# A change to a kernel

A Trainium2 kernel in raw Bass. Each change is traced through the code before it is run; then its result is given, and at the end why.

## The inputs

From the reference program:

~~~python
D_MODEL = 1024
BATCH = 1
SEQ = 256
DEPTH = 2
HEAD_DIM = 64
N_HEADS_A = 8
N_HEADS_B = 8
N_KV_B = 2
GQA_GROUP = N_HEADS_B // N_KV_B
DILATED_BRANCHES = ((128, 1), (512, 4), (2048, 16))
SWA_WINDOW = 128
BLK = 128
ROPE_THETA = 10000.0
D_FF = 3584
N_EXPERTS = 8
TOP_K = 2
RMS_EPS = 1e-5
WIDTH_A = N_HEADS_A * HEAD_DIM
WIDTH_B = N_HEADS_B * HEAD_DIM
KV_WIDTH_B = N_KV_B * HEAD_DIM
MIX_WIDTH = WIDTH_A + WIDTH_B
IN_SIZES = (WIDTH_A, WIDTH_A, WIDTH_A, WIDTH_B, KV_WIDTH_B, KV_WIDTH_B)
IN_WIDTH = sum(IN_SIZES)
IN_SPLITS = tuple(int(c) for c in np.cumsum(IN_SIZES)[:-1])
N_DENSE = (DEPTH + 1) // 2
N_MOE = DEPTH // 2
DEPTH_2 = 1
CTX_LEN = 256
GRID_W = 64
N_HEADS = 8
D_ATTN = N_HEADS * 2 * HEAD_DIM
D_HYENA = D_MODEL
SHORT_CONV = 3
FILTER_EMB = 33
FILTER_ORDER = 64
DECAY_TARGET = 1e-2
FAST_DECAY_PCT = 0.3
SLOW_DECAY_PCT = 1.5
D_FF_2 = 2816
Q_BLOCK = 128
N_MOD = 9
N_PROJ = 3 * D_HYENA + 3 * D_ATTN + 2 * D_MODEL
EPS = 1e-6
_drawn_inputs = setup_inputs
def setup_inputs(seed=0):
    out = dict(first_inputs(seed))
    for name, value in second_inputs(seed + 1).items():
        if name != "x":
            out[name + "_2"] = value
    return out
def setup_inputs(seed=0):
    import zlib
    import numpy as np
    out = dict(_drawn_inputs(seed))
    spreads = {}
    factors = {'mix_norm_a': 3.757,
     'mix_norm_b': 3.913,
     'sinks': 4.783,
     'ffn_norm': 3.191,
     'final_norm': 2.795,
     'b_ada_2': 3.733,
     'norm_g_2': 4.8,
     'hy_conv_b_2': 36.881,
     'filt_b1_2': 4.479,
     'filt_b2_2': 4.377,
     'filt_b3_2': 3.135,
     'filt_freq_2': 8.0,
     'lambda_k1_2': 24.632,
     'subln_g_2': 64.0,
     'lambda_q2_2': 3.835,
     'lambda_k2_2': 6.613}
    for name, (base, spread) in spreads.items():
        noise = np.random.default_rng([zlib.crc32(name.encode()), seed]).standard_normal(out[name].shape)
        drawn = base * np.exp(spread * noise) if base else spread * noise
        out[name] = jnp.asarray(drawn.astype(out[name].dtype))
    for name, factor in factors.items():
        out[name] = (out[name] * factor).astype(out[name].dtype)
    return out
~~~

## The kernel

This version passes the check below. Parts that the changes do not touch are left out, as marked.

~~~python
import math
from contextlib import ExitStack
import numpy as np
import concourse.bass as bass
from concourse import mybir
F32 = mybir.dt.float32
F32R = mybir.dt.float32r
I32 = mybir.dt.int32
U32 = mybir.dt.uint32
ALU = mybir.AluOpType
ACT = mybir.ActivationFunctionType
X = mybir.AxisListType.X
P = 128
SEQ = 256
D = 1024
KC = D // P
# ... lines 17 to 19 left out
FF = 3584
# ... lines 21 to 23 left out
BW = 512
FB = 256
NB1 = FF // FB
NB2 = FF2 // FB
NADA = 9 * D // BW
SCALE = HD ** -0.5
# ... lines 30 to 64 left out
    half = HD // 2
# ... lines 66 to 95 left out
        at, cols, off = {}, [], 0
# ... lines 97 to 103 left out
def build(nc, t, out, AT1, N1, AT2, N2):
    ctx = ExitStack()
    with ctx:
# ... lines 107 to 112 left out
        with nc.sbuf_tensor("hTR", [P, KC, SEQ], F32R) as hTR:
            pass
        hT = sb("hT", [P, KC, SEQ])
        with nc.sbuf_tensor("hcTR", [P, KC, SEQ], F32R) as hcTR:
            pass
        hcT = sb("hcT", [P, KC, SEQ])
        with nc.sbuf_tensor("xnR", [P, TILES, D], F32R) as xnR:
            pass
        xn = sb("xn", [P, TILES, D])
        with nc.sbuf_tensor("ringL", [P, 2, KC, BW], F32R) as ringL:
            pass
        ringA = sb("ringA", [P, 2, KC, BW])
        with nc.sbuf_tensor("ringH", [P, 2, KC // 2, BW], F32R) as ringH:
# ... lines 126 to 159 left out
        with nc.sbuf_tensor("arena", [P, AR_N], F32) as arena:
            pass
        with nc.sbuf_tensor("arenaR", [P, AR_N], F32R) as arenaR:
            pass
        with nc.sbuf_tensor("xs", [P, 2, KC, SEQ], F32R) as xs:
# ... lines 165 to 167 left out
        xgs = sb("xgs", [P, 2, KC, P], F32R)
        As = sb("As", [P, 2, 2, KC // 2, BW], F32R)
# ... lines 170 to 183 left out
        S = [ar(3584, 4, 384), ar(5120, 4, 384)]
# ... lines 185 to 189 left out
        def high(name, n, h):
            if name[:2] == "in":
                return As[:, n % 2, h, :, :]
            if name[:3] == "out" and n == 0:
                return As[:, 1, h, :, :]
            return Bh[:, h, :, :] if n == 1 and name in ("out0", "out1", "wo") else ringH[:, h, :, :]
# ... lines 196 to 229 left out
        split_u = [arenaR[:, o:o + 2048].rearrange("p (k n) -> p k n", k=KC) for o in (H0, H0 + 2048)]
        split_h = [hcTR, hTR]
# ... lines 232 to 246 left out
        ps = ctx.enter_context(nc.psum_tensor("ps", [P, 8, 512], F32))
# ... lines 248 to 267 left out
        pn_std, pn_xn, pn_tp, pn_hi, pn_lo = (sem(n) for n in ("pn_std", "pn_xn", "pn_tp", "pn_hi", "pn_lo"))
        nrm_std, nrm_xn, nt_tp, nt_act, nt_dve = (sem(n) for n in ("nrm_std", "nrm_xn", "nt_tp", "nt_act", "nt_dve"))
        pj_act, pj_dve = sem("pj_act"), sem("pj_dve")
        silu_done, h_ready, tp_done, hdT_ready, down_done, acc_free = (sem(n) for n in ("silu_done", "h_ready", "tp_done", "hdT_ready", "down_done", "acc_free"))
        A_high, A_split = sem("A_high"), sem("A_split")
        B_high, B_low = sem("B_high"), sem("B_low")
        hd_high = sem("hd_high")
        xs_high, xs_split, xr_high, xr_split, xg_high, xg_split = (sem(n) for n in ("xs_high", "xs_split", "xr_high", "xr_split", "xg_high", "xg_split"))
# ... lines 276 to 291 left out
        xh_high, xh_low, z_first, i_lin, u_high, u_split = (sem(n) for n in ("xh_high", "xh_low", "z_first", "i_lin", "u_high", "u_split"))
        o_scaled, ot_tp, ot_hi, ot_lo = (sem(n) for n in ("o_scaled", "ot_tp", "ot_hi", "ot_lo"))
# ... lines 294 to 297 left out
        A_LANDED, TILES_THROUGH, landed, through = [], [], [[0, 0], [0, 0]], 0
# ... lines 299 to 307 left out
        def proj(name, nb, tiles=2, by="both", split=False):
# ... lines 309 to 312 left out
            ja += {"both": nb * tiles // 2, "act": nb * tiles}.get(by, 0)
            jd += {"both": nb * tiles // 2, "dve": nb * tiles}.get(by, 0)
        def ffn(name, nb, times=1, loads=2):
# ... lines 316 to 329 left out
        ADA = {}
# ... lines 331 to 355 left out
        LATE_BANK = {("q2", 0): 0, ("q2", 1): 2, ("kv2", 0): 2, ("kv2", 1): 4, ("kv2", 2): 0, ("kv2", 3): 2, ("hyo", 0): 6, ("hyo", 1): 4}
# ... lines 357 to 362 left out
        PN, at = {}, dict(std=0, xn=0, tp=0, hi=0, lo=0)
        for nm in ("attn0", "mix0", "ffn0", "attn1", "mix1", "ffn1", "ff0x", "ff1"):
            mixed, plain = nm[:3] == "mix", nm in ("ffn1", "ff0x")
            PN[nm] = dict(at, mixed=mixed, plain=plain)
            for key, add_ in (("std", 2), ("xn", 4 if mixed else 2), ("tp", 4), ("hi", 2 if plain else 4), ("lo", 2 if plain else 4)):
                at[key] += add_
        def tokens(nm):
            return x_tok if nm == "ff0x" else xn[:, :, :]
        def rows_at(nm, tt, hf):
            return 2 * hf + tt if PN[nm]["mixed"] else 2 * tt + hf
        def rows_bank(nm, tt, hf):
            return 4 + 2 * hf + tt if PN[nm]["mixed"] else 2 + hf if nm == "ff0x" else 2 * tt + hf
        COL_OF = {m: j for j, m in enumerate((0, 1, 3, 4, 6, 7))}
        GATE_OF = {2: ((0, 0), (1, 1)), 5: ((2, 0),), 8: ((3, 0),)}
        UNITS = [1 if n // 2 in COL_OF else len(GATE_OF[n // 2]) for n in range(NADA)]
        def units_before(n):
# ... lines 379 to 385 left out
        def pairs(eng, nb, first=0, straight=False):
            lo, hi = first // 2, nb // 2
# ... lines 388 to 399 left out
        def blocks(eng, nb, body, head=1):
# ... lines 401 to 413 left out
        def ffn_count(p, T, e, i, u, tt, back=0):
            return e * (2 * p["nb"]) + i * 4 + (2 * u + (tt + 1) * (2 // T) - 2 * back + p["s"])
        def thru(p, T, e, i, u, tt, back=0):
# ... lines 417 to 436 left out
        def _(sp):
# ... lines 438 to 445 left out
            def load_A(a, n, w, width=BW, first=0):
                v = w2d(w)
                for h in range(2):
                    if a >= 2:
                        half_free(a, h)
                    sl = slice(4 * h, 4 * h + 4)
# ... lines 452 to 458 left out
            def load_ffn(p, wg, wu, wd, e=0, ring=None, also=None):
                nb = p["nb"]
                vd = wd.rearrange("(k p) n -> p k n", p=P)
                def A(n, i, u):
                    a0 = p["a"] + u
                    for h in range(2):
                        if isinstance(i, int) and i == 0 and a0 - 2 not in SPLIT:
                            half_free(a0, h)
                        else:
                            sp.wait_ge(A_split, e * (2 * nb) + i * 4 + (2 * (p["q"] + u) - 3 + h))
                        sl = slice(4 * h, 4 * h + 4)
                        sp.dma_start(ringA[:, a0 % 2, sl, 0:FB], w2d(wg)[:, sl, bass.ds(n * FB, FB)]).then_inc(A_full[a0 % 2][h], 16)
                        sp.dma_start(ringA[:, a0 % 2, sl, FB:BW], w2d(wu)[:, sl, bass.ds(n * FB, FB)]).then_inc(A_full[a0 % 2][h], 16)
# ... lines 472 to 500 left out
            def load_experts(p, wg, wu, wd):
                nb = p["nb"]
                def A(e, i, u):
                    a0 = p["a"] + u
                    for h in range(2):
                        if isinstance(e, int) and e == 0 and isinstance(i, int) and i == 0:
                            half_free(a0, h)
                        else:
                            sp.wait_ge(A_split, e * (2 * nb) + i * 4 + (2 * (p["q"] + u) - 3 + h))
                        sl = slice(4 * h, 4 * h + 4)
                        sp.dma_start(ringA[:, a0 % 2, sl, :], w2d((wg, wu)[u](e))[:, sl, bass.ds(i * BW, BW)]).then_inc(A_full[a0 % 2][h], 16)
# ... lines 512 to 551 left out
            rows = [("attn_norm", 16), ("ffn_norm", 16), ("mix_norm_a", 8), ("mix_norm_b", 8), ("norm_g_2", 48),
# ... lines 553 to 592 left out
            sp.wait_ge(x_ready, XR["ff0x"])
# ... lines 594 to 617 left out
            load_ffn(ph["ff1"], t["w_ff_in_2"][D:2 * D, 0:FF2], t["w_ff_in_2"][D:2 * D, FF2:2 * FF2], t["w_ff_out_2"][FF2:2 * FF2, :], ring=(tile_done, last))
# ... lines 619 to 623 left out
            sp.wait_ge(out_done, 64)
        @block.tensor
# ... lines 626 to 631 stand in the diff
            def norm(c):
                for k in range(KC):
# ... lines 634 to 646 left out
            def turn_rows(nm, tt, hf):
                p = PN[nm]
                pe.wait_ge(pn_xn, p["xn"] + (2 * hf + tt if p["mixed"] else tt) + 1)
# ... lines 650 to 655 stand in the diff
                nb, T = p["nb"], p["tiles"]
                if p["ja"]:
                    pe.wait_ge(pj_act, p["ja"])
                    pe.wait_ge(pj_dve, p["jd"])
                for n in range(nb):
                    a0 = p["a"] + n
                    cols = FB if nb % 2 and n == nb - 1 else BW
                    for tt in range(T):
# ... lines 664 to 676 stand in the diff
                            if h == 0:
                                after(n, tt)
                        m.then_inc(tile_done, 1)
            def project(p, lhs, bank=lambda u, tt: 4 + 2 * u + tt, last_cols=BW, between=None):
                nb, T = p["nb"], p["tiles"]
# ... lines 682 to 684 left out
                for n, i, u in pairs(pe, nb, straight=not p["ja"]):
                    a0 = p["a"] + u
                    cols = last_cols if nb % 2 and isinstance(n, int) and n == nb - 1 else BW
                    for tt in range(T):
                        if not (isinstance(n, int) and n < 2):
                            pe.wait_ge(*emptied(p, i - 1, u, tt))
                        for k in range(KC):
                            if tt == 0 and k % 4 == 0:
                                pe.wait_ge(A_full[a0 % 2][k // 4], i * 16 + A_LANDED[a0])
# ... lines 694 to 699 left out
            def feed(p, lhs, T, e=0, ready=None, xsm=None, after=None, head=1, leads=True, drains=True, rows=None, turns_free=None, halves=False):
                nb = p["nb"]
# ... lines 702 to 712 stand in the diff
                            elif tt == 0:
                                for hf in range(2):
                                    turn_rows(rows, 1, hf)
                            else:
                                m.then_inc(A_lo_free, 1)
                def gu(i, u, h):
                    early = rows and isinstance(i, int) and i == 0 and u == 1 and h == 0
                    a_ = e * (2 * nb) + i * 4 + (2 * (p["q"] + u) + h + 1)
                    for tt in range(T):
                        bank = tt if T == 2 else u
                        if h == 0:
# ... lines 724 to 735 stand in the diff
                            m.then_inc(tile_done, 2 // T)
                    if h == 0:
                        m.then_inc(A_lo_free, 1)
                def turn(i, u):
                    for tt in range(T):
                        pe.wait_ge(h_ready, ffn_count(p, T, e, i, u, tt))
                        v = ffn_count(p, T, e, i, u, tt, 1)
                        if started(v):
                            pe.wait_ge(hdT_ready, v)
                        for q in range(2):
                            m = tr(ps[:, 2 + tt, q * P:(q + 1) * P], hh[:, tt if T == 2 else u, q * P:(q + 1) * P], ident)
# ... lines 747 to 758 stand in the diff
                def down(i, u, tts=range(T), weights=None):
                    first = isinstance(i, int) and i == 0 and u == 0
                    for tt in tts:
# ... lines 762 to 772 stand in the diff
                                           start=first and q == 0 and n == 0, stop=q == 1 and n == 2, skip_group_check=True)
                        m.then_inc(down_done, 2 // T)
                def body(i, u, last):
                    lead = leads and isinstance(i, int) and i == 0 and u == 0
                    prev = (i, 0) if u else (i - 1, 1)
                    if lead and rows:
# ... lines 779 to 793 left out
                    if after and isinstance(i, int):
# ... lines 795 to 801 stand in the diff
                        full, half = ffn_count(moe, 2, e, i - 1, 1, 1), ffn_count(moe, 2, e, i, 0, tt, 1)
                        if T == 2 and u == 0 and started(half):
                            pe.wait_ge(hdT_ready, half)
# ... lines 805 to 816 stand in the diff
                    m.then_inc(A_lo_free, 1)
            def turn_part(e, i, u, T, bank=2, follows=True):
                for tt in range(T):
                    pe.wait_ge(h_ready, ffn_count(moe, T, e, i, 1, tt))
                    v = ffn_count(moe, T, e, i, u, tt, 1)
                    if follows and started(v):
                        pe.wait_ge(hdT_ready, v)
# ... lines 824 to 827 left out
            def turn_pair(e, i):
                pe.wait_ge(h_ready, ffn_count(moe, 1, e, i, 1, 0))
                v = ffn_count(moe, 1, e, i, 0, 0, 1)
                if started(v):
                    pe.wait_ge(hdT_ready, v)
# ... lines 833 to 835 left out
            def down_part(e, i, u, T, weights=None, qs=range(2)):
                first = isinstance(i, int) and i == 0 and u == 0
# ... lines 838 to 848 stand in the diff
                    if 1 in qs:
                        m.then_inc(down_done, 2 // T)
# ... lines 851 to 857 stand in the diff
                            down_part(e, i, part, 2)
                blocks(pe, NB1, body)
# ... lines 860 to 876 left out
            def expert(e):
                first, final = isinstance(e, int) and e == 0, isinstance(e, int) and e == NE - 1
                def after(n):
                    if n == NB1 - 2 and not final:
# ... lines 881 to 890 stand in the diff
                        turn_part(e, i, 1, 1, 3, False)
                        down_part(e, i - 1, u, 1, qs=(1,))
                        down_part(e, i, 0, 1, down_home(moe, moe["b"]))
# ... lines 894 to 896 left out
                    if isinstance(i, int):
                        after(2 * i + u)
                blocks(pe, NB1, body, 2)
            def spread_row(n, bank=1):
# ... lines 901 to 909 left out
                else:
                    for q, (g, who) in enumerate(GATE_OF[m]):
                        pe.wait_ge(spread_copied, units_before(n) + q if bank == 1 else units_before(16))
                        mm(ps[:, bank if bank == 1 else bank + q, :], k1("pick")[:, who * P:(who + 1) * P], arow[:, n % 2, :], start=True, stop=True).then_inc(spread, 1)
            def modulation(n, bank=1):
# ... lines 915 to 918 left out
                a0 = ADA[n][0]
                for k in range(KC):
                    if k % 4 == 0:
                        pe.wait_ge(A_full[a0 % 2][k // 4], A_LANDED[a0])
# ... lines 923 to 927 left out
            def heads(l):
# ... lines 929 to 933 left out
                def turn_heads(c):
# ... lines 935 to 938 left out
                    for tt in range(TILES):
                        rows = qkv[:, tt, c * P:(c + 1) * P] if c < 8 else qkv[:, tt, 1536 + (c - 8) * P:1536 + (c - 7) * P] if c < 12 else kdup[:, tt, (c - 12) * P:(c - 11) * P]
# ... lines 941 to 1089 left out
            def context_tile(q):
                p, tt = ph["kvc"], q % 2
                a0 = p["a"] + q // 2
                if q >= 2:
                    pe.wait_ge(pj_act, p["ja"] + q - 1)
                for k in range(KC):
                    if tt == 0 and k % 4 == 0:
                        pe.wait_ge(A_full[a0 % 2][k // 4], A_LANDED[a0])
# ... lines 1098 to 1101 left out
            def filter_layer(j):
# ... lines 1103 to 1106 left out
                mm(ps[0:64, 2, 0:SEQ], flt[0:kk, 64 * j:64 * j + 64], rhs, start=True, stop=True).then_inc(f_mm, 1)
# ... lines 1108 to 1130 left out
            pe.wait_ge(acc_free, ph["ff1"]["f"])
# ... lines 1132 to 1139 left out
            for q in range(8):
# ... lines 1141 to 1146 left out
                for tt in range(TILES):
                    last = mm(ps[:, 4 + q % 4, :], dft[:, tt, fc * P:(fc + 1) * P], src[tt][:, half * 512:(half + 1) * 512],
                              start=tt == 0, stop=tt == TILES - 1)
                last.then_inc(k_mm, 1)
            pe.wait_ge(f_h, 4)
            for c in range(KC):
# ... lines 1153 to 1166 stand in the diff
                        last = tr(ps[:, 2 * (2 - half) + tt, c * P:(c + 1) * P], folds[half][:, c, tt * P:(tt + 1) * P], ident)
                    last.then_inc(ut_tp, 1)
            fwd = k2("fwd").rearrange("p (c f) -> p c f", c=4)
            p = ph["z"]
            for n in range(6):
# ... lines 1172 to 1187 stand in the diff
                        elif j == 3:
# ... lines 1189 to 1193 left out
            def spectrum(half):
# ... lines 1195 to 1197 left out
                for fc, part in enumerate((0, 1, 1, 0)):
                    last = mm(ps[:, 4 + fc, :], fwd[:, fc, :], utok[:, part, half * 512:(half + 1) * 512], start=True, stop=True)
                last.then_inc(u_mm, 1)
            def inverse(c):
# ... lines 1202 to 1217 stand in the diff
                        m.then_inc(A_lo_free, 1)
            spectrum(0)
            late("q2", 0, 0, split_h)
            pe.wait_ge(folded, 2)
            turn_u(1)
            late("q2", 0, 1, split_h)
            late("q2", 1, 0, split_h)
# ... lines 1225 to 1234 left out
            late("kv2", 0, 1, split_h)
            for n in range(1, 4):
                for h in range(2):
                    late("kv2", n, h, split_h)
# ... lines 1239 to 1246 stand in the diff
                c = 2 * (i % 4)
                if i == 4 or i == 8:
# ... lines 1249 to 1259 left out
            def scores(n):
# ... lines 1261 to 1263 left out
                for m in range(2):
                    last = mm(ps[:, 4 + 2 * (n % 2) + m, :], qT2[HD * m:HD * m + HD, h, tt * P:(tt + 1) * P], kT2[HD * m:HD * m + HD, h, :], start=True, stop=True)
                last.then_inc(s2_mm, 1)
            def gates_part(n):
                p, tile, half = ph["gt2"], n // 2, n % 2
                tt, bank = tile % 2, 1 + 2 * (tile % 2)
# ... lines 1270 to 1276 stand in the diff
                elif tt == TILES - 1:
# ... lines 1278 to 1306 left out
                turn_out(O2, 0, hf)
# ... lines 1308 to 1318 stand in the diff
                            m.then_inc(A_lo_free, 1)
                    if n == 1 and h == 0:
                        pe.wait_ge(y_mixed, 2)
                        turn_out(YH, 4, 0)
# ... lines 1323 to 1334 stand in the diff
                    m.then_inc(A_lo_free, 1)
# ... lines 1336 to 1338 left out
            for hf in range(2):
                turn_rows("ff1", 0, hf)
            feed(ph["ff1"], split_stream, 2, rows="ff1", halves=True)
        @block.gpsimd
        def _(pool):
# ... lines 1344 to 1368 left out
            pool.wait_ge(pn_xn, PN["ffn1"]["xn"] + 2)
# ... lines 1370 to 1378 left out
            for e in range(NE):
                pool.wait_ge(acc_free, ph["moe"]["f"] + e + 1)
# ... lines 1381 to 1385 left out
            pool.wait_ge(pn_lo, PN["ff0x"]["lo"] + 2)
            for w, (gain, bias, rows_, fac) in enumerate(((1, 2, (0, 1), 0.5), (3, 5, (2,), 1.0), (5, 8, (3,), 0.5))):
                pool.dma_start(vec_row, t["b_ada_2"][bias * D:(bias + 1) * D].partition_broadcast(P)).then_inc(gain_in, 16)
# ... lines 1389 to 1399 left out
        def _(act):
# ... lines 1401 to 1431 left out
            def tile_stats(nm, tt, src, wait, cols=None, j=None):
# ... lines 1433 to 1435 left out
                sl = slice(0, D) if cols is None else cols
# ... lines 1437 to 1439 left out
            def rows_high(nm, tt, hf, scale):
                p = PN[nm]
                act.wait_ge(pn_tp, p["tp"] + rows_at(nm, tt, hf) + 1)
                for j in range(4):
                    k = 4 * hf + j
                    dst = hT[:, k, tt * P:(tt + 1) * P] if p["plain"] else xs[:, 0, k, tt * P:(tt + 1) * P]
                    last = A(dst, ps[:, rows_bank(nm, tt, hf), j * P:(j + 1) * P], ACT.Copy, scale=scale(k))
                last.then_inc(pn_hi, 1)
            def late_high(p, n, h):
                a0 = p["a"] + n
# ... lines 1450 to 1458 left out
                nb, T = p["nb"], p["tiles"]
# ... lines 1460 to 1471 left out
                    act.wait_ge(tile_done, e * (2 * p["nb"]) + i * 4 + TILES_THROUGH[p["a"] + u - 1])
# ... lines 1473 to 1629 left out
                        act.wait_ge(tile_done, e * (2 * NB1) + nxt[0] * 4 + TILES_THROUGH[ph["moe"]["a"] - 1])
# ... lines 1631 to 1832 left out
                        tile_stats("ff0x", tt, x, [(x_ready, XR["final"])])
# ... lines 1834 to 1942 left out
            def weigh(n):
# ... lines 1944 to 1946 left out
                for m in range(2):
                    last = A(E2[:, n % 2, m, :], ps[:, 4 + 2 * (n % 2) + m, :], ACT.Exp, bias=small[:, 400 + 2 * (n % 2) + m:401 + 2 * (n % 2) + m],
                             scale=SCALE, accum_out=small[:, 404 + 2 * (n % 2) + m:405 + 2 * (n % 2) + m])
# ... lines 1950 to 1974 left out
            A(small[:, 432:448], small[:, 416:432], ACT.Sqrt, scale=1.0 / P, bias=epsc[1e-6]).then_inc(sl_std, 1)
            late_high(ph["dao"], 0, 1)
            def out_high(at, hf, **kw):
                for tt in range(TILES):
                    act.wait_ge(ot_tp, at + 2 * hf + tt + 1)
                    A(hcTR[:, 4 * hf:4 * hf + 4, tt * P:(tt + 1) * P], ps[:, 2 * hf + tt, :].rearrange("p (k n) -> p k n", k=4), ACT.Copy, **kw).then_inc(ot_hi, 1)
# ... lines 1981 to 2001 left out
            def mixed_root(tt):
# ... lines 2003 to 2005 left out
                A(std[:, tt:tt + 1], ss[:, 2 + tt:3 + tt], ACT.Sqrt, bias=std[:, 2 + tt:3 + tt], scale=1.0 / D).then_inc(wo_std, 1)
            scale, shift = mod_cols(2, 0)
            def split_rows(tt):
                sl = slice(tt * P, (tt + 1) * P)
                act.wait_ge(pn_tp, PN["ff1"]["tp"] + 2 * tt + 2)
                for j in range(4):
                    last = A(hT[:, 4 + j, sl], ps[:, 2 * tt + 1, j * P:(j + 1) * P], ACT.Identity, scale=scale(4 + j), bias=shift(4 + j))
                ch.done(last)
                act.wait_ge(pn_plain, tt + 1)
                for hf in range(2):
                    A(xs[:, 0, 4 * hf:4 * hf + 4, sl], hT[:, 4 * hf:4 * hf + 4, sl], ACT.Copy).then_inc(pn_hi, 1)
            mixed_first(0)
            A_parts(ph["ff1"], 0, 0, 0, 0, fresh=True)
            mixed_root(0)
            mixed_first(1)
            tile_stats("ff1", 0, x, [(x_mixed, 1)])
# ... lines 2022 to 2025 left out
            tile_stats("ff1", 1, x, [(x_mixed, 2)])
# ... lines 2027 to 2031 left out
            for tt in range(TILES):
# ... lines 2033 to 2036 left out
                act.wait_ge(down_done, ph["ff1"]["s"] + 2 * NB2 - 1 + tt)
                A(fnrow[:, 0:BW], ps[:, 5 + 2 * tt, :], ACT.Square, accum_out=ss[:, 2 + tt:3 + tt]).then_inc(squared, 1)
                act.wait_ge(squared, 2 * TILES + 2 * tt + 2)
                A(std[:, tt:tt + 1], ss[:, 2 + tt:3 + tt], ACT.Sqrt, bias=std[:, 2 + tt:3 + tt], scale=1.0 / D).then_inc(fin_std, 1)
        @block.vector
        def _(dve):
# ... lines 2043 to 2059 left out
            def chunks(c, scale, dst, bias=None, parts=None):
                for k in range(1, KC, 2):
                    dve.wait_ge(nt_tp, 8 * c + k + 1)
                    if bias is None:
                        V.tensor_scalar(dst[:, k, :], ps[:, norm_bank(k), 0:SEQ], scale(k), None, ALU.mult).then_inc(nt_dve, 1)
                    else:
                        V.tensor_scalar(dst[:, k, :], ps[:, norm_bank(k), 0:SEQ], scale(k), bias(k), ALU.mult, ALU.add).then_inc(nt_dve, 1)
                    if parts is not None and k % 4 == 3:
                        x_low(dst, parts, k // 4, xs_high, xs_split)
            def x_low(src, done, h, high, split):
                dve.wait_ge(high, 2 * done + h + 1)
# ... lines 2071 to 2077 left out
            def rows_low(nm, tt, hf, scale):
# ... lines 2079 to 2083 left out
                for j in range(4):
                    k = 4 * hf + j
                    sl = slice(tt * P, (tt + 1) * P)
# ... lines 2087 to 2092 left out
            def weight_low(p, n, h):
                a0 = p["a"] + n
                cols = FB if p["nb"] % 2 and n == p["nb"] - 1 else BW
# ... lines 2096 to 2098 left out
            def copy_out(p, dst, last_cols=BW, bank=lambda u, tt: 4 + 2 * u + tt):
                nb, T = p["nb"], p["tiles"]
                for n, i, u in pairs(dve, nb, straight=True):
                    cols = last_cols if nb % 2 and n == nb - 1 else BW
# ... lines 2103 to 2570 left out
                        last = V.tensor_scalar(hT[:, 4 + j, tt * P:(tt + 1) * P], ps[:, 3, j * P:(j + 1) * P], m["scale"](4 + j), m["bias"](4 + j), ALU.mult, ALU.add)
# ... lines 2572 to 2581 left out
                        tile_scale("ff0x", tt, x, tt + 1)
# ... lines 2583 to 2786 left out
            def out_low(at, hf, gain=None):
                for tt in range(TILES):
                    dve.wait_ge(ot_hi, at + 2 * hf + tt + 1)
                    dst = (slice(None), slice(4 * hf, 4 * hf + 4), slice(tt * P, (tt + 1) * P))
                    src = ps[:, 2 * hf + tt, :].rearrange("p (k n) -> p k n", k=4)
                    if gain is None:
                        V.tensor_tensor(hTR[dst], src, f32(hcTR[dst]), ALU.subtract).then_inc(ot_lo, 1)
                    else:
                        V.scalar_tensor_tensor(hTR[dst], src, gain, f32(hcTR[dst]), ALU.mult, ALU.subtract).then_inc(ot_lo, 1)
# ... lines 2796 to 2831 left out
            cols = mod_cols(2, 0)
            def plain_rows(tt):
                dve.wait_ge(pn_tp, PN["ff1"]["tp"] + 2 * tt + 1)
                for j in range(4):
                    last = V.tensor_scalar(hT[:, j, tt * P:(tt + 1) * P], ps[:, 2 * tt, j * P:(j + 1) * P], cols["scale"](j), cols["bias"](j), ALU.mult, ALU.add)
                last.then_inc(pn_plain, 1)
            def split_rows(tt):
                for hf in range(2):
                    dve.wait_ge(pn_hi, PN["ff1"]["hi"] + 2 * tt + hf + 1)
                    part = (slice(None), slice(4 * hf, 4 * hf + 4), slice(tt * P, (tt + 1) * P))
                    V.tensor_tensor(xs[:, 1, 4 * hf:4 * hf + 4, tt * P:(tt + 1) * P], hT[part], f32(xs[:, 0, 4 * hf:4 * hf + 4, tt * P:(tt + 1) * P]), ALU.subtract).then_inc(pn_lo, 1)
# ... lines 2843 to 2847 left out
            tile_scale("ff1", 0, x, 1)
# ... lines 2849 to 2853 left out
            tile_scale("ff1", 1, x, 2)
# ... lines 2855 to 2890 left out
~~~

## The check

Each version is built for the chip and then run in the instruction-level simulator with its race detector on. The run must end, and the outputs must be finite and agree with the reference within bounds. A version can fail by a data race, a semaphore race, a deadlock, NaN or inf, wrong values, a read of memory that it has not written, or a refusal by the build. The simulator fills memory that was never written with NaN and refuses most reads of bytes that still belong to an earlier tile.

## Change 1, to the kernel above

~~~diff
--- before.py
+++ after.py
@@ -626,6 +626,7 @@
         def _(pe):
             mm = nc.tensor.matmul
             tr = nc.tensor.transpose
+            LOW_ROWS_LAST, LOW_WEIGHTS_LAST = ((0, 0), (0, 1), (1, 0)), ((0, 0), (1, 0), (0, 1))
             def idle_products(n):
                 for _ in range(n):
                     mm(ps[:, 0, :], ident, c1[:, 0:BW], start=True, stop=True)
@@ -650,6 +651,8 @@
                 for j in range(4):
                     last = tr(ps[:, rows_bank(nm, tt, hf), j * P:(j + 1) * P], tokens(nm)[:, tt, (4 * hf + j) * P:(4 * hf + j + 1) * P], ident)
                 last.then_inc(pn_tp, 1)
+            def rows_high(nm, tt, hf):
+                pe.wait_ge(pn_hi, PN[nm]["hi"] + rows_at(nm, tt, hf) + 1)
             def rows_split(nm, tt, hf):
                 pe.wait_ge(pn_lo, PN[nm]["lo"] + rows_at(nm, tt, hf) + 1)
             def project_split(p, nm, after):
@@ -664,13 +667,17 @@
                         if n >= 2:
                             pe.wait_ge(*emptied(p, n // 2 - 1, n % 2, tt))
                         for h in range(2):
-                            if tt == 0:
-                                pe.wait_ge(A_split, 2 * (p["q"] + n) + h + 1)
-                            if n == 0:
-                                rows_split(nm, tt, h)
-                            for k in range(4 * h, 4 * h + 4):
-                                hi, lo = high(p["name"], n, h)[:, k % 4, 0:cols], ringL[:, a0 % 2, k, 0:cols]
-                                for m_, (l, w) in enumerate(((0, hi), (0, lo), (1, hi))):
+                            for m_, (l, r) in enumerate(LOW_WEIGHTS_LAST if n else LOW_ROWS_LAST):
+                                if m_ == 0 and tt == 0:
+                                    pe.wait_ge(A_high, 2 * (p["q"] + n) + h + 1)
+                                if m_ == 0 and n == 0:
+                                    (rows_split if PN[nm]["mixed"] else rows_high)(nm, tt, h)
+                                if r and tt == 0:
+                                    pe.wait_ge(A_split, 2 * (p["q"] + n) + h + 1)
+                                if l and n == 0:
+                                    rows_split(nm, tt, h)
+                                for k in range(4 * h, 4 * h + 4):
+                                    w = ringL[:, a0 % 2, k, 0:cols] if r else high(p["name"], n, h)[:, k % 4, 0:cols]
                                     m = mm(ps[:, 4 + 2 * (n % 2) + tt, 0:cols], xs[:, l, k, tt * P:(tt + 1) * P], w, start=k == 0 and m_ == 0, stop=k == KC - 1 and m_ == 2)
                             if tt == T - 1 and h == 0:
                                 m.then_inc(A_lo_free, 1)
@@ -702,11 +709,16 @@
                 def gu_rows():
                     for tt in range(T):
                         for h in range(2):
-                            if tt == 0:
-                                pe.wait_ge(A_split, 2 * p["q"] + h + 1)
-                            rows_split(rows, tt, h)
-                            for k in range(4 * h, 4 * h + 4):
-                                for n, (l, r) in enumerate(((0, 0), (0, 1), (1, 0))):
+                            for n, (l, r) in enumerate(LOW_ROWS_LAST):
+                                if n == 0:
+                                    if tt == 0:
+                                        pe.wait_ge(A_high, 2 * p["q"] + h + 1)
+                                    rows_high(rows, tt, h)
+                                if r and tt == 0:
+                                    pe.wait_ge(A_split, 2 * p["q"] + h + 1)
+                                if l:
+                                    rows_split(rows, tt, h)
+                                for k in range(4 * h, 4 * h + 4):
                                     m = mm(ps[:, tt, :], lhs(l, tt, k), As[:, h, r, k % 4, :], start=k == 0 and n == 0, stop=k == KC - 1 and n == 2)
                             if h == 1:
                                 m.then_inc(tile_done, 1)
@@ -724,12 +736,17 @@
                             v = ffn_count(p, T, e, i, u, tt, 3 - T)
                             if started(v):
                                 pe.wait_ge(h_ready, v)
-                        if tt == 0:
-                            pe.wait_ge(A_split, a_)
-                            if isinstance(i, int) and i == 0 and u == 0:
+                        fresh = tt == 0 and isinstance(i, int) and i == 0 and u == 0
+                        for n, (l, r) in enumerate(LOW_ROWS_LAST if fresh else LOW_WEIGHTS_LAST):
+                            if n == 0 and tt == 0:
+                                pe.wait_ge(A_high, a_)
+                            if n == 0 and fresh:
+                                pe.wait_ge(xs_high, ready + h)
+                            if r and tt == 0:
+                                pe.wait_ge(A_split, a_)
+                            if l and fresh:
                                 pe.wait_ge(xsm, ready + h)
-                        for k in range(4 * h, 4 * h + 4):
-                            for n, (l, r) in enumerate(((0, 0), (0, 1), (1, 0))):
+                            for k in range(4 * h, 4 * h + 4):
                                 w = Bs[:, k // 2, r, k % 2 * BW:(k % 2 + 1) * BW] if early else As[:, h, r, k % 4, :]
                                 m = mm(ps[:, bank, :], lhs(l, tt, k), w, start=k == 0 and n == 0, stop=k == KC - 1 and n == 2)
                         if h == 1:
@@ -747,12 +764,16 @@
                         m.then_inc(tp_done, 2 // T)
                 def down_halves(i, u, weights):
                     for tt in range(T):
-                        pe.wait_ge(hdT_ready, ffn_count(p, T, e, i, u, tt))
+                        pe.wait_ge(hd_high, ffn_count(p, T, e, i, u, tt))
                         if tt == 0:
-                            pe.wait_ge(B_low, e * nb + i * 2 + (p["b"] + u + 1))
+                            pe.wait_ge(B_high, e * nb + i * 2 + (p["b"] + u + 1))
                         for half in range(2):
-                            for q in range(2):
-                                for n, (l, r) in enumerate(((0, 0), (0, 1), (1, 0))):
+                            for n, (l, r) in enumerate(LOW_ROWS_LAST):
+                                if r and tt == 0:
+                                    pe.wait_ge(B_low, e * nb + i * 2 + (p["b"] + u + 1))
+                                if l:
+                                    pe.wait_ge(hdT_ready, ffn_count(p, T, e, i, u, tt))
+                                for q in range(2):
                                     m = mm(ps[:, 4 + 2 * tt + half, :], hds[:, tt, l, q, :], weights[r][:, q, half * 512:(half + 1) * 512],
                                            start=False, stop=q == 1 and n == 2, skip_group_check=True)
                             m.then_inc(down_done if half else acc_half, 1)
@@ -762,11 +783,15 @@
                         buf = tt if T == 2 else u
                         if first and tt == 0 and (p["f"] or not isinstance(e, int)):
                             pe.wait_ge(acc_free, e + p["f"])
-                        pe.wait_ge(hdT_ready, ffn_count(p, T, e, i, u, tt))
+                        pe.wait_ge(hd_high, ffn_count(p, T, e, i, u, tt))
                         if tt == 0:
-                            pe.wait_ge(B_low, e * nb + i * 2 + (p["b"] + u + 1))
-                        for q in range(2):
-                            for n, (l, r) in enumerate(((0, 0), (0, 1), (1, 0))):
+                            pe.wait_ge(B_high, e * nb + i * 2 + (p["b"] + u + 1))
+                        for n, (l, r) in enumerate(LOW_ROWS_LAST):
+                            if r and tt == 0:
+                                pe.wait_ge(B_low, e * nb + i * 2 + (p["b"] + u + 1))
+                            if l:
+                                pe.wait_ge(hdT_ready, ffn_count(p, T, e, i, u, tt))
+                            for q in range(2):
                                 for half in range(2):
                                     w = Bs[:, q, r, :] if weights is None else weights[r][:, q, :]
                                     m = mm(ps[:, 4 + 2 * tt + half, :], hds[:, buf, l, q, :], w[:, half * 512:(half + 1) * 512],
@@ -795,7 +820,7 @@
                         after(2 * i + u)
                 blocks(pe, nb, body, head)
             moe = ph["moe"]
-            def gate_or_up(e, i, u, h, T, lhs, ready, rows_split_):
+            def gate_or_up(e, i, u, h, T, lhs, ready, rows_high_, rows_split_):
                 for tt in range(T):
                     bank = u if T == 1 else 2 * u + tt
                     if h == 0:
@@ -805,12 +830,18 @@
                         if started(full):
                             pe.wait_ge(h_ready if u else silu_done, full)
                     if tt == 0:
-                        pe.wait_ge(A_split, e * (2 * NB1) + i * 4 + (2 * (moe["q"] + u) + h + 1))
-                        if isinstance(i, int) and i == 0 and u == 0:
+                        pe.wait_ge(A_high, e * (2 * NB1) + i * 4 + (2 * (moe["q"] + u) + h + 1))
+                    fresh = tt == 0 and isinstance(i, int) and i == 0 and u == 0
+                    if fresh:
+                        pe.wait_ge(rows_high_, ready + h)
+                    for n, (l, r) in enumerate(LOW_ROWS_LAST if fresh else LOW_WEIGHTS_LAST):
+                        if r and tt == 0:
+                            pe.wait_ge(A_split, e * (2 * NB1) + i * 4 + (2 * (moe["q"] + u) + h + 1))
+                        if l and fresh:
                             pe.wait_ge(rows_split_, ready + h)
-                    for k in range(4 * h, 4 * h + 4):
-                        for n, (l, r) in enumerate(((0, 0), (0, 1), (1, 0))):
-                            m = mm(ps[:, bank, :], lhs(l, tt, k), As[:, h, r, k % 4, :], start=k == 0 and n == 0, stop=k == KC - 1 and n == 2)
+                        for k in range(4 * h, 4 * h + 4):
+                            w = As[:, h, r, k % 4, :]
+                            m = mm(ps[:, bank, :], lhs(l, tt, k), w, start=k == 0 and n == 0, stop=k == KC - 1 and n == 2)
                     if h == 1:
                         m.then_inc(tile_done, 2 // T)
                 if h == 0:
@@ -838,11 +869,15 @@
                 for tt in range(T):
                     if first and tt == 0:
                         pe.wait_ge(acc_free, e + moe["f"])
-                    pe.wait_ge(hdT_ready, ffn_count(moe, T, e, i, u, tt))
+                    pe.wait_ge(hd_high, ffn_count(moe, T, e, i, u, tt))
                     if tt == 0:
-                        pe.wait_ge(B_low, e * NB1 + i * 2 + (moe["b"] + u + 1))
-                    for q in qs:
-                        for n, (l, r) in enumerate(((0, 0), (0, 1), (1, 0))):
+                        pe.wait_ge(B_high, e * NB1 + i * 2 + (moe["b"] + u + 1))
+                    for n, (l, r) in enumerate(LOW_ROWS_LAST):
+                        if r and tt == 0:
+                            pe.wait_ge(B_low, e * NB1 + i * 2 + (moe["b"] + u + 1))
+                        if l:
+                            pe.wait_ge(hdT_ready, ffn_count(moe, T, e, i, u, tt))
+                        for q in qs:
                             for half in range(2):
                                 m = mm(ps[:, 4 + 2 * tt + half, :], hds[:, u if T == 1 else tt, l, q, :], (Bs[:, q, r, :] if weights is None else weights[r][:, q, :])[:, half * 512:(half + 1) * 512],
                                        start=first and q == 0 and n == 0, stop=q == 1 and n == 2, skip_group_check=True)
@@ -851,7 +886,7 @@
             def all_tokens(e):
                 def body(i, u, last):
                     for h in range(2):
-                        gate_or_up(e, i, u, h, 2, split_stream, 1, xr_split)
+                        gate_or_up(e, i, u, h, 2, split_stream, 1, xr_high, xr_split)
                     if u:
                         for part in range(2):
                             turn_part(e, i, part, 2)
@@ -881,10 +916,10 @@
                         turn_taken(e + 1)
                 def body(i, u, last):
                     lead = first and isinstance(i, int) and i == 0
-                    gate_or_up(e, i, u, 0, 1, lambda l, tt, k: xgs[:, l, k, :], 2 * e + 1, xg_split)
+                    gate_or_up(e, i, u, 0, 1, lambda l, tt, k: xgs[:, l, k, :], 2 * e + 1, xg_high, xg_split)
                     if not u and not lead:
                         turn_pair(e, i - 1)
-                    gate_or_up(e, i, u, 1, 1, lambda l, tt, k: xgs[:, l, k, :], 2 * e + 1, xg_split)
+                    gate_or_up(e, i, u, 1, 1, lambda l, tt, k: xgs[:, l, k, :], 2 * e + 1, xg_high, xg_split)
                     if last and final:
                         down_part(e, i - 1, u, 1, qs=(0,))
                         turn_part(e, i, 0, 1)
@@ -1153,14 +1188,18 @@
                 last = mm(ps[:, 3, c:c + 1], hs[:, 1, c * P:(c + 1) * P], ones[:, 0:1], start=True, stop=True)
             last.then_inc(rn_mm, 1)
             pe.wait_ge(k_copied, 8)
-            def products(p, n, h, dst, tt, lhs):
-                for k in range(4 * h, 4 * h + 4):
-                    w = high(p["name"], n, h)[:, k % 4, :], ringL[:, (p["a"] + n) % 2, k, :]
-                    for m_, (l, q) in enumerate(((0, 0), (0, 1), (1, 0))):
-                        m = mm(dst, lhs[l][:, k, tt * P:(tt + 1) * P], w[q], start=k == 0 and m_ == 0, stop=k == KC - 1 and m_ == 2)
+            def products(p, n, h, dst, tt, lhs, low=None):
+                for m_, (l, r) in enumerate(LOW_ROWS_LAST if low else LOW_WEIGHTS_LAST):
+                    if r and tt == 0:
+                        pe.wait_ge(A_split, 2 * (p["q"] + n) + h + 1)
+                    if l and low:
+                        pe.wait_ge(*low)
+                    for k in range(4 * h, 4 * h + 4):
+                        w = ringL[:, (p["a"] + n) % 2, k, :] if r else high(p["name"], n, h)[:, k % 4, :]
+                        m = mm(dst, lhs[l][:, k, tt * P:(tt + 1) * P], w, start=k == 0 and m_ == 0, stop=k == KC - 1 and m_ == 2)
                 return m
-            def weights_split(p, n, h):
-                pe.wait_ge(A_split, 2 * (p["q"] + n) + h + 1)
+            def weights_high(p, n, h):
+                pe.wait_ge(A_high, 2 * (p["q"] + n) + h + 1)
             def turn_u(half):
                 for tt in range(TILES):
                     for c in range(4):
@@ -1172,16 +1211,18 @@
                 if n == 1:
                     pe.wait_ge(rn_read, 1)
                 for h in range(2):
-                    weights_split(p, n, h)
+                    weights_high(p, n, h)
                     if n == 0:
                         pe.wait_ge(xh_low, h + 1)
                     for j in range(4):
                         c = 4 * n + j
                         if h == 0 and n >= 2:
                             pe.wait_ge(z_used, c - 7)
-                        for k in range(4 * h, 4 * h + 4):
-                            w = ringH[:, h, k % 4, j * P:(j + 1) * P], ringL[:, (p["a"] + n) % 2, k, j * P:(j + 1) * P]
-                            for m_, (q, l) in enumerate(((0, 0), (0, 1), (1, 0))):
+                        for m_, (q, l) in enumerate(((0, 0), (0, 1), (1, 0))):
+                            if q and j == 0:
+                                pe.wait_ge(A_split, 2 * (p["q"] + n) + h + 1)
+                            for k in range(4 * h, 4 * h + 4):
+                                w = ringH[:, h, k % 4, j * P:(j + 1) * P], ringL[:, (p["a"] + n) % 2, k, j * P:(j + 1) * P]
                                 m = mm(ps[:, (c + 4) % 8, 0:SEQ], w[q], split_h[l][:, k, :], start=k == 0 and m_ == 0, stop=k == KC - 1 and m_ == 2)
                         if h:
                             m.then_inc(tile_done, 1)
@@ -1202,16 +1243,16 @@
                 for j, fc in enumerate((0, 3, 1, 2)):
                     last = mm(back(c)[:, j // 2 * P:(j // 2 + 1) * P], Y[:, fc, c * P:(c + 1) * P], inv[:, j, :], start=j % 2 == 0, stop=j % 2 == 1)
                 last.then_inc(i_mm, 1)
-            def late(nm, n, h, lhs):
+            def late(nm, n, h, lhs, low=None):
                 p, base = ph[nm], ph["q2"]
-                weights_split(p, n, h)
+                weights_high(p, n, h)
                 for tt in range(TILES):
                     before = {("q2", 1): (ut_copied, 4), ("kv2", 0): (pj_dve, base["jd"] + 2) if tt else (pj_act, base["ja"] + 2), ("kv2", 1): (y_ready, 2),
                               ("kv2", 2): (i_used, 4), ("kv2", 3): (pj_dve, base["jd"] + 3) if tt else (pj_act, base["ja"] + 3), ("hyo", 0): (i_used, KC),
                               ("hyo", 1): (pj_dve, base["jd"] + 4) if tt else (pj_act, base["ja"] + 4), ("q2", 0): (z_used, 22)}[nm, n]
                     if h == 0:
                         pe.wait_ge(*before)
-                    m = products(p, n, h, ps[:, LATE_BANK[nm, n] + tt, :], tt, lhs)
+                    m = products(p, n, h, ps[:, LATE_BANK[nm, n] + tt, :], tt, lhs, None if tt else low)
                     if h:
                         m.then_inc(tile_done, 1)
                     elif tt == TILES - 1:
@@ -1239,8 +1280,8 @@
             for n in range(2):
                 for h in range(2):
                     if n == 0:
-                        pe.wait_ge(u_split, 4 * (h + 1))
-                    late("hyo", n, h, split_u)
+                        pe.wait_ge(u_high, 4 * (h + 1))
+                    late("hyo", n, h, split_u, (u_split, 4 * (h + 1)) if n == 0 else None)
             pe.wait_ge(pj_act, ph["q2"]["ja"] + 6)
             pe.wait_ge(pj_dve, ph["q2"]["jd"] + 6)
             for i in range(12):
@@ -1270,7 +1311,7 @@
                 if half == 0 and tile >= 2:
                     pe.wait_ge(pj_act, p["ja"] + tile - 1)
                 if tt == 0:
-                    weights_split(p, tile // 2, half)
+                    weights_high(p, tile // 2, half)
                 m = products(p, tile // 2, half, ps[:, bank, :], tt, split_h)
                 if half:
                     m.then_inc(tile_done, 1)
@@ -1308,11 +1349,11 @@
             p = ph["dao"]
             for n in range(2):
                 for h in range(2):
-                    weights_split(p, n, h)
+                    weights_high(p, n, h)
                     for tt in range(TILES):
                         if n == 0:
-                            pe.wait_ge(ot_lo, 2 * h + tt + 1)
-                        m = products(p, n, h, ps[:, 4 + 2 * n + tt, :], tt, split_h)
+                            pe.wait_ge(ot_hi, 2 * h + tt + 1)
+                        m = products(p, n, h, ps[:, 4 + 2 * n + tt, :], tt, split_h, (ot_lo, 2 * h + tt + 1) if n == 0 else None)
                         if h:
                             m.then_inc(tile_done, 1)
                         elif tt == TILES - 1:
@@ -1323,12 +1364,12 @@
             free, p = p["jd"], ph["wo"]
             for n, h, tt in ((0, 0, 0), (0, 0, 1), (0, 1, 0), (1, 0, 0), (1, 1, 0), (0, 1, 1), (1, 0, 1), (1, 1, 1)):
                 if tt == 0:
-                    weights_split(p, n, h)
+                    weights_high(p, n, h)
                 if n == 0:
-                    pe.wait_ge(ot_lo, 4 + 2 * h + tt + 1)
+                    pe.wait_ge(ot_hi, 4 + 2 * h + tt + 1)
                 if h == 0:
                     pe.wait_ge(pj_dve, free + 2 * n + tt + 1)
-                m = products(p, n, h, ps[:, 4 + 2 * n + tt, :], tt, split_h)
+                m = products(p, n, h, ps[:, 4 + 2 * n + tt, :], tt, split_h, (ot_lo, 4 + 2 * h + tt + 1) if n == 0 else None)
                 if h:
                     m.then_inc(tile_done, 1)
                 elif tt == TILES - 1:
~~~

### Trace

1. Hunks in order.
 - `LOW_ROWS_LAST` and `LOW_WEIGHTS_LAST` are new orders of the three high/low products.
 - A PE-side `rows_high` waits on `pn_hi`.
 - `project_split` has its product loop outside k; it waits on `A_high`, then `A_split`, with rows by `pn_hi` (or `pn_lo` if mixed). Banks 4..7.
 - `gu_rows`: the same, with `rows_high`, into banks `tt` = 0, 1.
 - `gu`: `A_high`/`xs_high` first, `A_split`/`xsm` later.
 - `down_halves`, `down`, `down_part`: `hd_high`/`B_high` first, `hdT_ready`/`B_low` later. Banks 4..7.
 - `gate_or_up`: gains `rows_high_`, with `xr_high` and `xg_high` passed in.
 - `products`, `weights_high`, the z loop, `late`, `gates_part`, dao and wo: the same treatment, with `u_high` or `ot_hi` first and `u_split` or `ot_lo` as `low`.

2. Do the accumulation flags survive the loop swap? For h=0 the first matmul is k=0 with n=0, so `start` falls on the first write of the bank. The last is h=1, k=7, n=2, which carries `stop`. In `down`, the first visit to each half is q=0, n=0, and each half has its own bank. Every one of the 24 products of an output tile is still issued once. The flags hold.

3. Do the buffer releases still follow the last read? `m.then_inc(A_lo_free, 1)` and `tile_done` stay on the final matmul of their group. The Trainium skill's tensor-engine page says MATMULs complete in program order, so an increment on the last one covers the earlier ones. Nothing is released early.

4. Are low weights waited for wherever they are read? `if r and tt == 0: A_split` stands before the r=1 group of the first tile. Tile 1 follows on the same queue. In wo the visiting order is (0,0,0), (0,0,1), (0,1,0), (1,0,0), (1,1,0), then the tt=1 visits, so every (n,h) meets tt=0 first. In the z loop j=0 waits for the rest. This closes.

5. Low rows: in `gu`, `fresh` covers i=0, u=0, tt=0, where `if l and fresh` waits on `xsm`; the removed wait was also only at tt=0. `xs_high, ready + h` has the same unit as `xs_split`, one count per half. In `project_split` the n=0 pass waits per (tt,h), and n≥1 follows. The rows are ordered before their reads.

6. The old waits did a second job: a low part formed from PSUM means that the bank is read until the low part is done. So each place needs a bank comparison. For `project_split` non-mixed rows, `rows_bank` is `2 * tt + hf`, banks 0..3, and outputs go to `4 + 2 * (n % 2) + tt`, banks 4..7. These are disjoint. Mixed rows lie in banks 4..7, and there the code keeps `rows_split` before the first product. Both cases close.

7. dao: `out_low` reads `ps[:, 2 * hf + tt, :]`, banks 0..3, after `ot_hi`. The products write 4..7. `turn_out(YH, 4, 0)` comes at n=1, h=0, after all four `ot_lo` values of n=0. wo writes banks 4..7 under its `pj_dve` waits. No overlap there.

8. Down: turned rows sit in bank `2 + tt`, and the outputs in `4 + 2 * tt + half`. Reuse of the turn bank waits `hdT_ready` in `turn`. The unit of `hd_high` is set in lines left out. No bank overlap shows.

9. `gu_rows` writes `ps[:, tt, :]`: bank 0 for tt=0, bank 1 for tt=1. For ordinary rows, `rows_bank(nm, 0, 0)` = 0 and `rows_bank(nm, 0, 1)` = 1. The output bank is therefore the bank that held the turned rows. Does `pn_hi` show that bank 0 has been read for good?

10. Case "ff1". `plain_rows` (DVE) copies bank `2 * tt` to `hT` and raises `pn_plain`. ACT copies bank `2 * tt + 1` to `hT`, then waits `pn_plain`, and only then writes `xs[:, 0]` with `pn_hi`. The low part is `hT[part]` minus `xs`, all SBUF. At `pn_hi` both banks 0 and 1 are finished with. For "ff1" the new order is sound.

11. Case "ffn0". `plain` is `nm in ("ffn1", "ff0x")`, so "ffn0" is not plain and not mixed. ACT `rows_high` waits `pn_tp`, writes `xs[:, 0, k, ...]` from `ps[:, rows_bank(nm, tt, hf), ...]` and increments `pn_hi`. No exact transposed copy goes to `hT` in this branch. The low part is exact minus high, and the exact transposed value then exists only in PSUM, so DVE `rows_low` has to read the same bank after the high part is ready. Its body is partly left out, but no other printed buffer holds the value.

12. Does "ffn0" come through `gu_rows`? The call is in left-out lines. PE waits on `pn_lo` through `rows_split`, which has two printed users: `project_split` and `gu_rows`. "ffn0" feeds the dense FFN of layer 0, which is a `feed`, and not a projection. `feed` also has a `turns_free` argument that the "ff1" call does not give, which points to another `feed` call. "ff0x" has only 2 `pn_lo` counts, too few for `gu_rows`, which asks for 4. That leaves "ffn0".

13. Run it with base b = `PN["ffn0"]["hi"]`. At tt=0, h=0, n=0, PE waits `A_high` and `pn_hi >= b + 1`. ACT raises b+1 when the four 128-column pieces of bank 0 have been copied. That same event can release DVE to read bank 0 for the low part. PE now issues k=0..3 into `ps[:, 0, :]`, k=0 with `start=True`, overwriting all 512 columns. `rows_split` for (0,0) and `A_split` come only at the later n groups. Nothing orders DVE's reads before these four writes.

14. Before the change, `rows_split(rows, tt, h)` preceded the first matmul and `pn_lo` showed that DVE had finished with bank 0. The removed order was what held it. The skill's PSUM page says that a TensorE write and a VectorE read on one bank × quadrant raise a collision, and that colliding reads mostly return wrong data. At tt=1 the output is bank 1, whose rows (0,1) were waited by `pn_lo` in the tt=0 pass, so only bank 0 is exposed.

15. Other places: `late("hyo")` writes banks 6, 7 and 4, 5 after `u_high`; the source of the u low part is left out, as are those of `xr` and `xg`. Each new wait is met no later than its old counterpart, since each low part follows its high part, so no new deadlock shows.

16. Weighing: the one fault found is bank 0 in `gu_rows` for the first layer's FFN rows. DVE still has to read it while PE may write it, on the schedule that the new waits invite. It would be reported as an unordered access or bank conflict before any value comparison. The left-out `feed` call and `rows_low` body are the remaining doubt. Forecast: a data race.

Verdict before the run: it fails with a data race (chance of passing: 14 in 100).

### Result

The version failed with a data race.

~~~text
PsumBankConflict: PSUM bank conflict (core 0): PE WRITE(ps) and the earlier DVE READ(ps) both use PSUM bank 0, partitions 0-31, and nothing orders them: the earlier instruction is DVE instruction #170 and engine PE is only synchronized with DVE instructions through #167.
Prior Instruction I-13720 : DVE TensorScalarPtr wait:S[pn_hi]>=9 out=[dt.float32r@xs_set+2048:[[4096, 128], [1, 128]]] in=[dt.float32@ps_set:[[4096, 128], [1, 128]], dt.float32@vcol_set+16:[[384, 128], [1, 1]], dt.float32@xs_set:[[4096, 128], [1, 128]]] op0=AluOpType.mult reverse0=False op1=AluOpType.subtract reverse1=False apply_transpose=False is_tensor_scalar_addr=False is_scalar_tensor_tensor=True is_tensor_tensor_scan=False negate_second_output=False 
Current Instruction I-2101 :  PE Matmult wait:S[pn_hi]>=9 out=[dt.float32@ps_set:[[4096, 128], [1, 512]]] in=[dt.float32r@As_set:[[8192, 128], [1, 512]], dt.float32r@xs_set:[[4096, 128], [1, 128]]] start_tensor_calc=True stop_tensor_calc=False tile_size=(128, 128) tile_position=(0, 0) 
~~~

## Trying a fix

Step 13 found it. DVE I-13720 and PE I-2101 both wait `S[pn_hi]>=9`, which is the "ffn0" base 8 plus 1, and meet in bank 0. PE is synchronized through DVE #167, not #170. Only the (0,0) visit of `gu_rows` needs `rows_split` first; "ff1" does not.

~~~diff
--- before.py
+++ after.py
@@ -714,5 +714,5 @@
                                     if tt == 0:
                                         pe.wait_ge(A_high, 2 * p["q"] + h + 1)
-                                    rows_high(rows, tt, h)
+                                    (rows_high if tt or h or rows == "ff1" else rows_split)(rows, tt, h)
                                 if r and tt == 0:
                                     pe.wait_ge(A_split, 2 * p["q"] + h + 1)
~~~

For "ffn0" the first write of bank 0 now follows `pn_lo`, so DVE has read it. The (0,1) visit writes that same bank, and its own `rows_split` covers bank 1 before tt=1 writes there. The wait stood at this place before the change, so it adds no deadlock. "ff1" keeps the early start by step 10. The doubt is a second fault behind `xr_high`, `xg_high` or `u_high`, whose sources are left out. Chance of passing: 78 in 100.

The patched version passed the check.

The run confirms that `rows_split` before the (0,0) products closes the conflict; the patched version was not run on a chip. It is a cure with no order beyond that bank's need. It gives up one overlap: for "ffn0" the high products of the (0,0) visit no longer run while the low rows of that visit are formed. The code shows no other place to mend. The sources of `xr_high`, `xg_high` and `u_high` stay unseen, and no run tested those hunks alone.

## Why change 1 failed

The rule is in the Trainium skill's PSUM page: a TensorE write and a VectorE read may not overlap in one bank and quadrant. Before the change, `rows_split(rows, tt, h)` stood ahead of the first product, so `pn_lo` showed that DVE's read of the bank was over. If the two accesses overlapped in time on a chip, the skill page says that an error is raised and that colliding reads mostly return wrong data.

The trace in hindsight. Steps 11 and 13 decided it, and both hold: the "ffn0" low part is taken from PSUM after the high part, and `pn_hi` alone does not protect that bank.

Step 11 inferred the body of `rows_low`, which is partly left out, and step 12 inferred the `feed` call for "ffn0". The message bears out both: the DVE instruction has `ps_set` and `xs_set` as inputs, and its wait value belongs to "ffn0". Steps 8 and 15 leave `hd_high`, `u_high`, `xr_high` and `xg_high` partly to unseen lines. The failing run does not settle those, although the check of the patched version met no fault there.

To carry over. When a matmul's wait is moved from the low-part semaphore to the high-part one, check whether the low part is still being formed from the PSUM bank that the matmul writes. The old wait may have guarded that bank as well as the operand.
